# A change to a kernel

A Trainium2 kernel in raw Bass for eight cores. Each change is traced through the code before it is run; then its result is given, and at the end why.

## The inputs

From the reference program:

~~~python
D_MODEL = 1024
BATCH = 8
SEQ = 2048
DEPTH = 1
DEC_BATCH = 32
DEC_SEQ = 1
PAST_LEN = 16384
PAGE_SIZE = 128
RET_HEADS = 8
RET_DK = 64
RET_DV = 128
RET_CHUNK = 128
ROPE_BASE = 10000.0
ATT_WINDOWS = (128, 512, 2048)
ATT_DILATIONS = (1, 4, 16)
ATT_GROUPS = 3
ATT_HEADS_PER_GROUP = 4
ATT_HEADS = ATT_GROUPS * ATT_HEADS_PER_GROUP
ATT_HD = 128
REL_BUCKETS = 32
REL_MAX_DIST = 2048
D_FF = 4 * D_MODEL
D_PLE = 256
NORM_EPS = 1e-6
RET_QK_W = RET_HEADS * RET_DK
RET_V_W = RET_HEADS * RET_DV
ATT_W = ATT_HEADS * ATT_HD
ATT_OUT_W = ATT_HEADS_PER_GROUP * ATT_HD
IN_SPLITS = (RET_QK_W, RET_QK_W, RET_V_W, RET_V_W, ATT_W, ATT_W, ATT_W, D_MODEL, D_MODEL)
N_IN = sum(IN_SPLITS)
kernel_name = "retention_dilated_swa_hybrid_step"
def setup_inputs(seed: int = 0) -> dict:
    key = jax.random.key(seed)
    ks = iter(jax.random.split(key, 40))
    f32 = jnp.float32
    def nrm(shape, scale):
        return jax.random.normal(next(ks), shape, f32) * scale
    def gain(shape):
        return 1.0 + 0.05 * jax.random.normal(next(ks), shape, f32)
    out = {
        "x_prompt": nrm((BATCH, SEQ, D_MODEL), 1.0),
        "x_sample": nrm((DEC_BATCH, DEC_SEQ, D_MODEL), 1.0),
        "state_ret": nrm((DEPTH, DEC_BATCH, RET_HEADS, RET_DK, RET_DV), 0.5),
    }
    for w in ATT_WINDOWS:
        lb = min(w, PAST_LEN)
        out["cache_k_w%d" % w] = nrm((DEPTH, DEC_BATCH, lb, ATT_HEADS_PER_GROUP, ATT_HD), 1.0)
        out["cache_v_w%d" % w] = nrm((DEPTH, DEC_BATCH, lb, ATT_HEADS_PER_GROUP, ATT_HD), 1.0)
    out.update({
        "p_prompt": nrm((DEPTH, BATCH, SEQ, D_PLE), 1.0),
        "p_sample": nrm((DEPTH, DEC_BATCH, DEC_SEQ, D_PLE), 1.0),
        "ln1_g": gain((DEPTH, D_MODEL)),
        "w_in": nrm((DEPTH, D_MODEL, N_IN), D_MODEL ** -0.5),
        "ret_gn_g": gain((DEPTH, RET_V_W)),
        "w_ret_br": nrm((DEPTH, RET_V_W, D_MODEL), RET_V_W ** -0.5),
        "w_att_br": nrm((DEPTH, ATT_OUT_W, D_MODEL), ATT_OUT_W ** -0.5),
        "w_out": nrm((DEPTH, D_MODEL, D_MODEL), D_MODEL ** -0.5),
        "ln2_g": gain((DEPTH, D_MODEL)),
        "w_up": nrm((DEPTH, D_MODEL, D_FF), D_MODEL ** -0.5),
        "w_down": nrm((DEPTH, D_FF, D_MODEL), D_FF ** -0.5),
        "w_ple": nrm((DEPTH, D_PLE, D_MODEL), D_PLE ** -0.5),
        "w_ple_gate": nrm((DEPTH, D_MODEL, D_MODEL), D_MODEL ** -0.5),
        "rel_bias": nrm((REL_BUCKETS, ATT_HEADS), 0.5),
        "lnf_g": gain((D_MODEL,)),
    })
    return out
~~~

## The kernel

This version passes the check below. Parts that the changes do not touch are left out, as marked.

~~~python
import math
import numpy as np
import ml_dtypes
import concourse.bass as bass
import concourse.mybir as mybir
from concourse.bass_utils import run_bass_kernel_spmd
F32 = mybir.dt.float32
BF16 = mybir.dt.bfloat16
AF = mybir.ActivationFunctionType
ALU = mybir.AluOpType
AX = mybir.AxisListType
S = 2048
# ... lines 13 to 44 left out
    def at(self, *key):
        if self.known is None:
            return None, 0
        name, value = self.known[key]
        return self.lines[name], value
# ... lines 50 to 53 left out
    def wait_ge(self, signal, value):
        if signal is not None and self.passed.get(signal.name, 0) < value:
            self.engine.wait_ge(signal.sem, value)
            self.passed[signal.name] = value
# ... lines 58 to 64 left out
def build_once(known):
    nc = bass.Bass("TRN2", target_bir_lowering=False)
    board = Board(nc, known)
    at = board.at
# ... lines 69 to 116 left out
    T, A, V, G, Y = nc.tensor, nc.scalar, nc.vector, nc.gpsimd, nc.sync
# ... lines 118 to 127 left out
    ps = nc.psum_tensor("psum", [128, 8, 512], F32).__enter__()
# ... lines 129 to 142 left out
    OB = OSC + 6144
# ... lines 144 to 158 left out
    identf = cfa("identf")
# ... lines 160 to 182 left out
    pe_mix = board.line("pe_mix")
# ... lines 184 to 186 left out
    act_cmb = board.line("act_cmb")
# ... lines 188 to 194 left out
    dve_smp = board.line("dve_smp")
# ... lines 196 to 212 left out
    def copy_caches(n):
        for _ in range(n):
            if d2d:
                to, of = d2d.pop(0)
                A.dma_start(out=to, in_=of).then_inc(*d2d_done("d2d", by=16))
# ... lines 218 to 222 left out
    bank_of = {}
    turn = {"g": 0}
    def gbank(key, *ends):
        b = turn["g"] % 3
        turn["g"] += 1
        claim(b, *ends)
        bank_of[key] = b
        return b
# ... lines 231 to 260 left out
        if it[0] in ("v", "smV"):
# ... lines 262 to 289 left out
    bias = views("bias", OB, 256, F32, 3)
    smq = views("smq", OSM, 512, F32, 2)
    smk = views("smk", OSM + 4096, 512, F32, 2)
    smx = smq[0]
# ... lines 294 to 296 left out
    sc_s = sm[:, 96:144]
    dd = sm[:, 144:192]
    ssm = sm[:, 192:196]
    ee = sm[:, 200:248]
    pT_s = view("pT_s", OB + 2048, 48, F32)
# ... lines 302 to 337 left out
    def qk_item(n):
        h, i = n // 20, n % 20
        if i >= 16:
# ... lines 341 to 347 stand in the diff
        EXTRA[8 + t // 2] += [("v", 2, t)]
    TURN_AFTER = {("k2", t + 1): t for t in range(15)}
    TURN_AFTER["v", 2, 0] = 15
# ... lines 351 to 357 stand in the diff
        FIRST.append(("v", 0, t))
        if t % 4 == 3:
            FIRST += [("v", 1, t - 3 + i) for i in range(4)] + ([qk_item(t - 3 + i) for i in range(4)] if t < 8 else [])
# ... lines 361 to 372 left out
    def is_staged(it):
        return it[0] in ("smK", "smV", "smA", "smQ", "kc0", "kc1") or rows_out(it) is not None
# ... lines 375 to 378 left out
    for i, it in enumerate(STAGED):
        KV_BUF[it] = 0 if it[0] in ("smA", "smQ", "kc0", "kc1") else i % 4
# ... lines 381 to 408 left out
    qsT = view("qsT", OSS + 12288, 512, F32)
    view_hpad = view("hpad", OSS + 14336, 1024, BF16)
# ... lines 411 to 418 stand in the diff
    mixT = view("mixT", OW, 8 * NT, BF16).rearrange("p (k n) -> p k n", k=8)
    T1OFF = [OSS, OV0, OV0 + 6144]
# ... lines 421 to 549 left out
    def pe_gather(h):
        b = gbank(("gth", h), ("own", h))
        pe.wait_ge(*at("pm"))
        pe.wait_ge(*at("ex", h))
        for i in range(2):
            T.matmul(ps[:, b, 16 * i:16 * (i + 1)], lhsT=ex0[:, 128 * i:128 * (i + 1)], rhs=in16, start=True, stop=True)
        T.matmul(ps[:, b, 32:160], lhsT=to_wide, rhs=ex1, start=True, stop=True).then_inc(*pe_tr("gth", h))
    def pe_weights(h):
# ... lines 558 to 560 left out
        T.matmul(ps[:, b, 16:80], lhsT=to_four, rhs=ey1, start=True, stop=True).then_inc(*pe_tr("wp", h))
# ... lines 562 to 624 left out
    def pe_ret_turn(c, i):
# ... lines 626 to 630 left out
        ins.then_inc(*pe_mix("qkTp", c))
    def pe_ret_scores(c, i):
# ... lines 633 to 641 left out
        ins.then_inc(*pe_mix("rsco", c))
    def pe_ret_update(c, i):
# ... lines 644 to 650 left out
        ins.then_inc(*pe_mix("upd", c))
    def pe_ret_out(c, i):
# ... lines 653 to 663 left out
        for h in range(8):
            pr_ = h // 2
            m = mT[(2 * i + h % 2) % 3].rearrange("p (a n) -> p a n", a=4)
            ins = T.matmul(ps[:, 6 + h % 2, 128 * pr_:128 * (pr_ + 1)], lhsT=m[:, pr_, :],
                           rhs=rv[i % 2][:, 128 * h:128 * (h + 1)], start=(c == 0), stop=True, skip_group_check=True)
        ins.then_inc(*pe_mix("out", c))
    def pe_new_turn():
        pe.wait_ge(*at("radd", 16, 0))
        claim(3, ("qsTe",))
        for a in range(4):
            ins = T.transpose(out=ps[:, 3, 128 * a:128 * (a + 1)], in_=rt[0][:, 128 * a:128 * (a + 1)], identity=identf)
        ins.then_inc(*pe_mix("qsTp"))
    def pe_new_update(pr_, i):
# ... lines 677 to 680 left out
        for b in range(4):
            for e2 in range(2):
                h = 2 * pr_ + e2
                ins = T.matmul(ps[64 * e2:64 * e2 + 64, ub, 128 * b:128 * (b + 1)],
                               lhsT=kmsk[:, 512 * b + 64 * h:512 * b + 64 * (h + 1)],
                               rhs=rv[i % 2][:, 128 * h:128 * (h + 1)], start=True, stop=True)
        ins.then_inc(*pe_mix("nupd", pr_))
    def pe_new_out():
# ... lines 689 to 692 left out
        for pr_ in range(4):
            for e2 in range(2):
                for b in range(4):
                    ins = T.matmul(ps[32 * b:32 * b + 32, 6 + e2, 128 * pr_:128 * (pr_ + 1)],
# ... lines 697 to 699 left out
        ins.then_inc(*pe_mix("out", 16))
    def pe_ret_back(c, i):
        pe.wait_ge(*at("ro", c))
        claim(3, ("retT", c))
# ... lines 704 to 709 stand in the diff
        for g in range(3):
            pe.wait_ge(*at("vrow", g, b))
        for h in range(4):
            for g in range(3):
                c = 16 * g + 4 * b + h
                ins = T.matmul(ps[:, bi, h:h + 1], lhsT=(smk[0], smk[1], smq[1])[g][:, 128 * h:128 * (h + 1)], rhs=pT_s[:, c:c + 1],
                               start=(g == 0), stop=(g == 2))
        ins.then_inc(*pe_mix("smvp", b))
    def pe_program():
        def tables():
# ... lines 720 to 722 left out
            for g in range(3):
                b = gbank(("tv", g), ("tv", g))
                T.matmul(ps[0:4, b, 0:383], lhsT=rbx[0:33, 4 * g:4 * g + 4], rhs=ohg[:, 383 * g:383 * (g + 1)],
                         start=True, stop=True).then_inc(*pe_gemm("tvp", g))
                b = gbank(("bs", g), ("bs", g))
                T.matmul(ps[:, b, 0:4], lhsT=ohs[:, 128 * g:128 * (g + 1)], rhs=rbx[0:33, 4 * g:4 * g + 4],
                         start=True, stop=True).then_inc(*pe_gemm("bsp", g))
            b = gbank(("gc",), ("gc",))
            pe.wait_ge(*at("g8"))
            T.transpose(out=ps[:, b, 0:8], in_=g8, identity=identf[0:8, 0:8]).then_inc(*pe_gemm("gcp"))
        def turn_x(t):
# ... lines 734 to 736 left out
            for k in range(8):
                i = T.transpose(out=bankbf(5 + t % 3)[:, k * 128:k * 128 + rows], in_=hb[t % 2][0:rows, k * 128:(k + 1) * 128],
                                identity=identb[0:rows, 0:rows])
# ... lines 740 to 742 left out
        for i in range(2):
            b = gbank(("gt", i), ("gt", i))
            T.matmul(bank(b), lhsT=ones, rhs=(grow, grow2)[i], start=True, stop=True).then_inc(*pe_gemm("gtp", i))
# ... lines 746 to 749 left out
        for it in FIRST:
# ... lines 751 to 754 left out
            pe_project(it)
            if it == ("v", 0, 1):
                tables()
# ... lines 758 to 766 stand in the diff
            h, x_ = value_step(s)
            if h is not None and h < 3 and x_ < 16:
                pe_turn(h, x_)
# ... lines 770 to 773 left out
            for it in EXTRA[s]:
                pe_project(it)
                if it in TURN_AFTER:
# ... lines 777 to 783 stand in the diff
        for i in range(-1, NCH):
            c = SEQ[i] if i >= 0 else None
            n = SEQ[i + 1] if i + 1 < NCH else None
# ... lines 787 to 806 stand in the diff
                pe_ret_gemm(n, 3)
            if c == 16:
                pe_new_update(0, i)
# ... lines 810 to 836 left out
        for f in range(8):
            wgr, wga, wrb = t1v[f % 3]
            for bi, (t0, w) in enumerate(NBLK):
# ... lines 840 to 863 left out
        def turn_h(t):
# ... lines 865 to 867 left out
            for k in range(8):
                ins = T.transpose(out=bankbf(6 + t % 2)[:, k * 128:k * 128 + rows], in_=h2[t % 2][0:rows, k * 128:(k + 1) * 128],
                                  identity=identb[0:rows, 0:rows])
# ... lines 871 to 910 left out
        for t in range(18):
            if t >= 1:
# ... lines 913 to 915 left out
                for k in range(8):
                    ins = T.transpose(out=bankbf(7)[:, k * 128:k * 128 + rows], in_=x2b[(t - 1) % 2][0:rows, k * 128:(k + 1) * 128],
                                      identity=identb[0:rows, 0:rows])
# ... lines 919 to 950 left out
    def act_project(it):
        kind = it[0]
        src = bank(bank_of[it])
        if kind in ("q", "k"):
# ... lines 955 to 971 left out
            A.copy(out=dst, in_=src).then_inc(*act_ev("ev", *it))
        elif kind == "v":
# ... lines 974 to 977 left out
            A.copy(out=vb[g][:, t, :], in_=src).then_inc(*act_ev("ev", *it))
        elif kind in ("smV", "smK", "smA", "smQ"):
# ... lines 980 to 984 left out
            if KV_PREV[it]:
                act.wait_ge(*at("kvo", *KV_PREV[it]))
            A.copy(out=kvst[KV_BUF[it]][0:4, 0:w], in_=src[0:4, 0:w]).then_inc(*act_ev("ev", *it))
    def act_turn_k2(t):
        act.wait_ge(*at("ktp", t))
        A.copy(out=kT4[:, :, 128 * t:128 * (t + 1)],
               in_=bankbf(bank_of["ktp", t])[:, 0:512].rearrange("p (h n) -> p h n", h=4)).then_inc(*act_ev("ktT", t))
    def act_probs(u):
# ... lines 993 to 999 left out
        for t, c, nk in segs(u)[0]:
            ins = A.activation(out=probs(u)[:, c:c + nk], in_=sc[u % 3][:, c:c + nk], func=AF.Exp,
                               bias=st[:, t:t + 1], accum_out=st[:, 16 + t:17 + t])
        ins.then_inc(*act_exp("exp", u))
    def act_turned(h, x_):
# ... lines 1005 to 1011 left out
        A.copy(out=pT[x_ % 2][:, 0:n], in_=bankbf(turn_bank(u))[:, 0:n]).then_inc(*act_pt("pte", u))
        if x_ < 4:
            act.wait_ge(*at("av", h - 1, 3))
            A.copy(out=pTw[:, 512 * x_:512 * (x_ + 1)], in_=bankbf(turn_bank(u))[:, 512:1024]).then_inc(*act_pt("pte", u + 16))
    def act_program():
        def square(t):
# ... lines 1018 to 1021 left out
            A.activation(out=jk[t % 2][0:rows, :], in_=xt[t % NX][0:rows, :], func=AF.Square,
                         accum_out=st0[t % 4][0:rows, 0:1]).then_inc(*act_sq("sq", t))
        def turned(t):
            rows = rows_of(t)
            act.wait_ge(*at("tr", t))
            A.copy(out=hT[:, :, 128 * t:128 * t + rows],
                   in_=bankbf(5 + t % 3).rearrange("p (k c) -> p k c", k=8)[:, :, 0:rows]).then_inc(*act_ev("hT", t))
        def tables():
            for g in range(3):
                act.wait_ge(*at("tvp", g))
                A.copy(out=tv[:, 383 * g:383 * (g + 1)], in_=ps[0:4, bank_of["tv", g], 0:383]).then_inc(*act_ev("tv", g))
                act.wait_ge(*at("bsp", g))
                A.copy(out=bs[:, 4 * g:4 * g + 4], in_=ps[:, bank_of["bs", g], 0:4]).then_inc(*act_ev("bs", g))
            act.wait_ge(*at("gcp"))
            A.copy(out=gcol, in_=ps[:, bank_of["gc", ], 0:8]).then_inc(*act_ev("gc"))
        A.dma_start(out=grow, in_=ln1g[0:1, 0:512]).then_inc(*c_gt("gr", by=16))
        A.dma_start(out=grow2, in_=ln1g[0:1, 512:1024]).then_inc(*c_gt("gr", by=16))
        for i in range(2):
            act.wait_ge(*at("gtp", i))
            A.copy(out=gt1[:, 512 * i:512 * (i + 1)], in_=bank(bank_of["gt", i])).then_inc(*act_ev("gt", i))
# ... lines 1042 to 1047 left out
        for it in FIRST:
# ... lines 1049 to 1059 left out
        for s in range(NIT):
            if s % 20 == 2 and 20 < s < 100:
                h = s // 20 - 1
                act.wait_ge(*at("dd", h))
                A.activation(out=ee, in_=dd, func=AF.Exp).then_inc(*act_cmb("ee", h))
# ... lines 1065 to 1070 stand in the diff
                act_project(qk_item(s + LEAD))
            for it in EXTRA[s]:
# ... lines 1073 to 1081 stand in the diff
            p = SEQ[i - 1] if i >= 1 else None
            if i == -1:
                act.wait_ge(*at("qkTp", n))
                A.copy(out=qkT[0], in_=bankbf(3)).then_inc(*act_mix("qkTe", n))
# ... lines 1086 to 1095 left out
            if c is not None and c < 15:
# ... lines 1097 to 1099 left out
                A.copy(out=Sb[c % 2], in_=S32).then_inc(*act_mix("Sb", c))
# ... lines 1101 to 1104 left out
            if n == 16:
                act.wait_ge(*at("qsTp"))
                A.copy(out=qsT, in_=bank(3)).then_inc(*act_mix("qsTe"))
            elif n is not None and i >= 0:
                act.wait_ge(*at("qkTp", n))
                A.copy(out=qkT[(i + 1) % 2], in_=bankbf(3)).then_inc(*act_mix("qkTe", n))
        act_ret_apply(15, NCH - 1)
        for f in range(8):
            for bi, (t0, w) in enumerate(NBLK):
                for j in range(2):
# ... lines 1115 to 1119 left out
                    A.activation(out=sg[n % 4][:, 0:w], in_=ps[:, bank_of["br", f, bi, j], 0:w],
# ... lines 1121 to 1128 left out
        for t in range(17):
# ... lines 1130 to 1133 left out
            A.activation(out=h2[t % 2][0:rows, :], in_=x1[t][0:rows, :], func=AF.Square,
                         accum_out=st2[t % 4][0:rows, 0:1]).then_inc(*act_sq("sq2", t))
# ... lines 1136 to 1138 left out
        for j in range(8):
            for fi in range(4):
                for bi, (t0, w) in enumerate(NBLK):
# ... lines 1142 to 1148 left out
                    A.activation(out=rl[nu % 4][:, 0:w], in_=ps[:, nu % 4, 0:w], func=AF.Relu).then_inc(*act_up("rl", j, fi, bi))
# ... lines 1150 to 1153 left out
        def squared(t):
# ... lines 1155 to 1158 left out
            A.activation(out=jk3[t % 2][0:rows, :], in_=x1[t][0:rows, :], func=AF.Square,
                         accum_out=st3[t % 4][0:rows, 0:1]).then_inc(*act_sq("sq3", t))
        ng = 0
        for t in range(18):
# ... lines 1163 to 1169 left out
            if t < 17:
# ... lines 1171 to 1174 left out
                A.copy(out=x2b[t % 2][0:rows, :], in_=x1[t][0:rows, :]).then_inc(*act_fin("x2b", t))
# ... lines 1176 to 1188 left out
    def act_ret_v(c, i, j):
# ... lines 1190 to 1192 left out
        A.copy(out=rv[i % 2][:, 512 * (j - 2):512 * (j - 1)], in_=bank(bank_of["rg", c, j])).then_inc(*act_mix("rvv", c, j))
# ... lines 1194 to 1197 left out
        A.activation(out=gs[i % 3][:, 512 * (j - 4):512 * (j - 3)], in_=bank(bank_of["rg", c, j]),
                     func=AF.Silu).then_inc(*act_mix("silu", c, j))
    def act_ret_raw(c, i):
# ... lines 1201 to 1204 left out
        for e2 in range(2):
            A.copy(out=raw4[:, :, e2, :], in_=bank(6 + e2).rearrange("p (a n) -> p a n", a=4)).then_inc(*act_mix("raw", c, e2))
# ... lines 1207 to 1214 left out
    def act_ret_back(c):
        act.wait_ge(*at("rTp", c))
        src = bankbf(3).rearrange("p (k c) -> p k c", k=8)
        if c < 16:
            A.copy(out=retT[:, :, 128 * c:128 * c + 128], in_=src).then_inc(*act_mix("retT", c))
        else:
            A.copy(out=retT[:, :, 2048:2052], in_=src[:, :, 0:128:32]).then_inc(*act_mix("retT", c))
    def dve_staged(it):
        if it[0] in ("v", "k2") and is_staged(it):
# ... lines 1224 to 1228 left out
        elif it[0] in ("kc0", "kc1"):
# ... lines 1230 to 1234 left out
        if KV_PREV[it]:
            dve.wait_ge(*at("kvo", *KV_PREV[it]))
        V.tensor_copy(out=kvst[KV_BUF[it]][:, 0:w], in_=bank(bank_of[it])[:, 0:w]).then_inc(*dve_ev("st", *it))
    def dve_scores(u):
# ... lines 1239 to 1241 left out
        dve.wait_ge(*at("bias", g, h))
# ... lines 1243 to 1245 left out
        for t, k, nk, c in runs(u):
            ins = V.scalar_tensor_tensor(out=sc[u % 3][:, c:c + k * nk].rearrange("p (i k) -> p i k", i=k),
                                         in0=ps[:, 3 + u % 2, c:c + k * nk].rearrange("p (i k) -> p i k", i=k), scalar=scale,
                                         in1=bias[g][:, 0:nk][:, ::-1].unsqueeze(1).broadcast_to([128, k, nk]), op0=ALU.mult, op1=ALU.add)
# ... lines 1250 to 1254 left out
        for t, k, nk, c in runs(u):
            ins = V.tensor_reduce(out=st[:, t:t + k], in_=sc[u % 3][:, c:c + k * nk].rearrange("p (i k) -> p i k", i=k),
                                  axis=AX.X, op=ALU.max, negate=True)
# ... lines 1258 to 1266 left out
        V.tensor_copy(out=pT[x_ % 2][:, 0:n], in_=bankbf(turn_bank(u))[:, 0:n]).then_inc(*dve_pt("pte", u))
# ... lines 1268 to 1272 left out
        dve.wait_ge(*at("av", h, blk))
        V.tensor_copy(out=attT[:, h, 512 * blk:512 * (blk + 1)], in_=bank(6 + blk % 2)).then_inc(*dve_ev("att", h, blk))
    def dve_spread(h):
# ... lines 1276 to 1282 stand in the diff
                        in0=st[:, 32:64].rearrange("p (m r) -> p m r", r=4).unsqueeze(2).broadcast_to([128, 8, 4, 4]),
                        in1=in4.unsqueeze(1).unsqueeze(3).broadcast_to([128, 8, 4, 4]), op=ALU.mult).then_inc(*dve_cmb("ex", h))
    def dve_merge1(h):
        nm2 = stat[h % 2][:, 64:80]
        b = bank_of["gth", h]
        dve.wait_ge(*at("gth", h))
        V.tensor_copy(out=ml[:, 0:32], in_=ps[:, b, 0:32])
        V.tensor_tensor(out=own.rearrange("p (s c a) -> p s a c", s=2, a=4),
                        in0=ps[:, b, 32:160].rearrange("p (s a c) -> p s a c", s=2, a=4),
                        in1=by32.unsqueeze(1).unsqueeze(3).broadcast_to([128, 2, 4, 16]), op=ALU.mult).then_inc(*dve_cmb("own", h))
        dve.wait_ge(*at("own", h))
        V.tensor_tensor(out=Nm, in0=ml[:, 0:16], in1=nm2, op=ALU.min)
        V.tensor_reduce(out=ml[:, 32:64], in_=own.rearrange("p (m a) -> p m a", a=4), axis=AX.X, op=ALU.add).then_inc(*dve_cmb("n1", h))
        dve.wait_ge(*at("n1", h))
        V.tensor_tensor(out=Nm, in0=Nm, in1=ml[:, 32:48], op=ALU.min).then_inc(*dve_cmb("n2", h))
# ... lines 1298 to 1300 left out
        V.tensor_tensor(out=dd[:, 0:32].rearrange("p (g t) -> p g t", g=2), in0=Nm.unsqueeze(1).broadcast_to([128, 2, 16]),
                        in1=ml.rearrange("p (g s t) -> p g s t", g=2, s=2)[:, :, 0, :], op=ALU.subtract)
        V.tensor_tensor(out=dd[:, 32:48], in0=Nm, in1=nm2, op=ALU.subtract).then_inc(*dve_cmb("dd", h))
    def dve_merge2(h):
        dve.wait_ge(*at("ee", h))
        V.tensor_tensor(out=dd[:, 0:32].rearrange("p (g t) -> p g t", g=2), in0=ee[:, 0:32].rearrange("p (g t) -> p g t", g=2),
                        in1=ml.rearrange("p (g s t) -> p g s t", g=2, s=2)[:, :, 1, :], op=ALU.mult)
        V.tensor_tensor(out=dd[:, 32:48], in0=ee[:, 32:48], in1=stat[h % 2][:, 80:96], op=ALU.mult).then_inc(*dve_cmb("dw", h))
        dve.wait_ge(*at("dw", h))
        V.tensor_reduce(out=Nm, in_=dd.rearrange("p (g i) -> p i g", g=3), axis=AX.X, op=ALU.add).then_inc(*dve_cmb("dn_", h))
        dve.wait_ge(*at("dn_", h))
        V.reciprocal(out=Nm, in_=Nm).then_inc(*dve_cmb("rc", h))
        if h:
            dve.wait_ge(*at("scl", 20 * (h - 1) + 19))
        dve.wait_ge(*at("rc", h))
        V.tensor_tensor(out=ml[:, 0:32].rearrange("p (g t) -> p g t", g=2), in0=ee[:, 0:32].rearrange("p (g t) -> p g t", g=2),
                        in1=Nm.unsqueeze(1).broadcast_to([128, 2, 16]), op=ALU.mult)
        V.tensor_tensor(out=wst[:, 32:48], in0=ee[:, 32:48], in1=Nm, op=ALU.mult).then_inc(*dve_cmb("w2", h))
        dve.wait_ge(*at("w2", h))
        V.tensor_tensor(out=ey0.rearrange("p (j i) -> p j i", j=8), in0=ml[:, 0:16].unsqueeze(1).broadcast_to([128, 8, 16]),
                        in1=in8.unsqueeze(2).broadcast_to([128, 8, 16]), op=ALU.mult)
        V.tensor_tensor(out=ey1.rearrange("p (a c) -> p a c", a=4), in0=ml[:, 16:32].unsqueeze(1).broadcast_to([128, 4, 16]),
                        in1=by32.unsqueeze(2).broadcast_to([128, 4, 16]), op=ALU.mult).then_inc(*dve_cmb("ey", h))
    def dve_weights(h):
# ... lines 1325 to 1328 left out
        V.tensor_copy(out=wst[:, 0:16], in_=ps[:, b, 0:16])
        V.tensor_tensor(out=own[:, 0:64].rearrange("p (a r i) -> p a i r", a=4, i=4),
                        in0=ps[:, b, 16:80].rearrange("p (a i r) -> p a i r", a=4, i=4),
                        in1=in4.unsqueeze(1).unsqueeze(3).broadcast_to([128, 4, 4, 4]), op=ALU.mult).then_inc(*dve_cmb("wx", h))
        dve.wait_ge(*at("wx", h))
        V.tensor_reduce(out=wst[:, 16:32], in_=own[:, 0:64].rearrange("p (t i) -> p t i", i=4), axis=AX.X,
                        op=ALU.add).then_inc(*dve_cmb("w", h))
    def dve_scale(u):
# ... lines 1337 to 1339 left out
        for t, c, nk in segs(u)[0]:
            p = probs(u)[:, c:c + nk]
            ins = V.tensor_scalar(out=p, in0=p, scalar1=wst[:, 16 * g + t:16 * g + t + 1], scalar2=None, op0=ALU.mult)
        ins.then_inc(*dve_scl("scl", u))
    def dve_new_scores(n):
        h, g = n // 3, n % 3
        dve.wait_ge(*at("sm1", n))
        V.tensor_reduce(out=sc_s[:, 16 * g + h:16 * g + 16:4], in_=smq[n % 2].rearrange("p (b e) -> p b e", b=4), axis=AX.X,
                        op=ALU.add).then_inc(*dve_smp("sm2", n))
        if h == 3:
            v = sc_s[:, 16 * g:16 * g + 16].rearrange("p (b h) -> p b h", b=4)
            dve.wait_ge(*at("sm2", n))
            dve.wait_ge(*at("bs", 2))
            V.scalar_tensor_tensor(out=v, in0=v, scalar=scale, in1=bs[:, 4 * g:4 * g + 4].unsqueeze(1).broadcast_to([128, 4, 4]),
                                   op0=ALU.mult, op1=ALU.add).then_inc(*(dve_smp("ssd") if g == 2 else dve_smp("ssg", g)))
    def dve_program():
        V.memset(ones, 1.0).then_inc(*dve_h("ones"))
        V.memset(rbx, 1.0).then_inc(*dve_h("rb1"))
        def scaled(t):
# ... lines 1359 to 1363 left out
            V.scalar_tensor_tensor(out=hb[t % 2][0:rows, :], in0=xt[t % NX][0:rows, :], scalar=st0[t % 4][0:rows, 2:3],
                                   in1=gt1[0:rows, :], op0=ALU.mult, op1=ALU.mult).then_inc(*dve_h("h", t))
        for t in range(17):
            scaled(t)
        for it in FIRST:
            dve_staged(it)
# ... lines 1370 to 1375 stand in the diff
            if h == 3 and x_ < 16:
                dve_scale(20 * h + x_)
                if x_ < 4:
                    dve_scale(20 * h + x_ + 16)
# ... lines 1380 to 1387 stand in the diff
                dve_staged(it)
            h, x_ = value_step(s - 1)
            if h is not None and x_ >= 4 and x_ % 4 == 0:
# ... lines 1391 to 1414 stand in the diff
        for i in range(-1, NCH):
            c = SEQ[i] if i >= 0 else None
# ... lines 1417 to 1424 left out
            if c == 16:
                for b in range(4):
                    dve.wait_ge(*at("radd", 16, 1))
                    ins = V.tensor_scalar(out=kmsk[:, 512 * b:512 * (b + 1)], in0=qkr[i % 2][:, 512:1024], scalar1=bd[:, b:b + 1],
                                          scalar2=None, op0=ALU.mult)
                ins.then_inc(*dve_mix("kmsk"))
                for pr_ in range(4):
                    dve.wait_ge(*at("nupd", pr_))
                    dve.wait_ge(*at("ssin"))
                    V.scalar_tensor_tensor(out=S_s[:, pr_], in0=S_s[:, pr_], scalar=gam1[:, pr_:pr_ + 1],
                                           in1=bank(su_of[16, pr_]).rearrange("p (b v) -> p b v", b=4), op0=ALU.mult,
                                           op1=ALU.add).then_inc(*dve_mix("Ss", pr_))
            elif c is not None:
                for e2 in range(2):
# ... lines 1439 to 1443 left out
                    V.tensor_tensor(out=mT[(2 * i + e2) % 3].rearrange("p (a n) -> p a n", a=4),
                                    in0=bank(su_of[c][e2]).rearrange("p (a n) -> p a n", a=4), in1=mask[:, e2],
                                    op=ALU.mult).then_inc(*dve_mix("mT", c, e2))
# ... lines 1447 to 1462 left out
            if 0 <= i < 4:
                dve.wait_ge(*at("smvp", i))
                V.tensor_copy(out=attT[:, :, 2048 + i:2049 + i], in_=ps[:, bank_of["smv", i], 0:4].unsqueeze(2)).then_inc(*dve_smp("smv", i))
        def fold(f):
# ... lines 1467 to 1470 left out
            V.tensor_tensor(out=t1v[f % 3][2], in0=rbv[f % 2], in1=gcol.unsqueeze(2).broadcast_to([128, 8, 128]),
                            op=ALU.mult).then_inc(*dve_ev("fold", f))
        fold(0)
        for f in range(8):
            for bi, (t0, w) in enumerate(NBLK):
# ... lines 1476 to 1481 left out
                V.tensor_tensor(out=m1[:, 0:w], in0=ps[:, bank_of["br", f, bi, 2], 0:w], in1=sg[(2 * n) % 4][:, 0:w],
                                op=ALU.mult).then_inc(*dve_up("m1", f, bi))
                dve.wait_ge(*at("s2", f, bi))
                dve.wait_ge(*at("br", f, bi, 3))
                V.tensor_tensor(out=m2[:, 0:w], in0=ps[:, bank_of["br", f, bi, 3], 0:w], in1=sg[(2 * n + 1) % 4][:, 0:w],
                                op=ALU.mult).then_inc(*dve_up("m2", f, bi))
# ... lines 1488 to 1491 left out
        def scaled2(t):
# ... lines 1493 to 1495 left out
            V.scalar_tensor_tensor(out=h2[t % 2][0:rows, :], in0=x1[t][0:rows, :], scalar=st2[t % 4][0:rows, 2:3],
                                   in1=ln2b[0:rows, :], op0=ALU.mult, op1=ALU.mult).then_inc(*dve_h("h2", t))
# ... lines 1498 to 1508 left out
        def add_down(j, t):
            rows = rows_of(t)
            for hf in range(2):
# ... lines 1512 to 1515 left out
                V.tensor_tensor(out=xv, in0=ps[0:rows, bank_of["dn", j, t, hf], :], in1=xv, op=ALU.add).then_inc(*dve_dn("dadd", j, t, hf))
        nu = 0
        for j in range(8):
            for fi in range(4):
                for bi, (t0, w) in enumerate(NBLK):
# ... lines 1521 to 1523 left out
                    V.tensor_tensor(out=rT[j % 2][:, fi, t0:t0 + w], in0=ps[:, nu % 4, 0:w], in1=rl[nu % 4][:, 0:w],
                                    op=ALU.mult).then_inc(*dve_up("um", j, fi, bi))
# ... lines 1526 to 1529 left out
        def last_norm(t):
# ... lines 1531 to 1533 left out
            V.scalar_tensor_tensor(out=x1[t][0:rows, :], in0=x1[t][0:rows, :], scalar=st3[t % 4][0:rows, 2:3],
                                   in1=lnfb[0:rows, :], op0=ALU.mult, op1=ALU.mult).then_inc(*dve_h("yv", t))
        ng = 0
        for t in range(18):
# ... lines 1538 to 1541 left out
            if t >= 1:
                u = t - 1
                rows = rows_of(u)
                for hf in range(2):
# ... lines 1546 to 1550 left out
                    V.tensor_tensor(out=s_[0:rows, :], in0=ps[0:rows, bank_of["pl", u, hf], :], in1=s_[0:rows, :],
                                    op=ALU.mult).then_inc(*dve_fin("gm", u, hf))
# ... lines 1553 to 1557 left out
    def dve_ret_rope(c, i, j):
# ... lines 1559 to 1576 left out
        V.tensor_tensor(out=a, in0=s4, in1=ct, op=ALU.mult)
        V.tensor_tensor(out=b, in0=s4[:, :, ::-1, :], in1=st, op=ALU.mult).then_inc(*dve_mix("rope", c, j))
    def dve_ret_stats(c, i):
# ... lines 1580 to 1590 left out
        V.tensor_tensor(out=df, in0=st[:, :, 1], in1=st[:, :, 4], op=ALU.subtract)
        V.tensor_tensor(out=ms, in0=st[:, :, 1], in1=st[:, :, 4], op=ALU.add)
        if c < 16:
            V.scalar_tensor_tensor(out=tt, in0=st[:, :, 2], scalar=1.0 / 128, in1=gE, op0=ALU.mult, op1=ALU.add).then_inc(*dve_mix("t1", c))
        else:
            V.tensor_scalar(out=tt, in0=st[:, :, 2], scalar1=1.0 / 128, scalar2=EPS, op0=ALU.mult, op1=ALU.add).then_inc(*dve_mix("t1", c))
        dve.wait_ge(*at("t1", c))
        V.tensor_tensor(out=df, in0=df, in1=df, op=ALU.mult)
        V.scalar_tensor_tensor(out=tt, in0=st[:, :, 5], scalar=1.0 / 128, in1=tt, op0=ALU.mult, op1=ALU.add).then_inc(*dve_mix("t2", c))
        dve.wait_ge(*at("t2", c))
        V.scalar_tensor_tensor(out=tt, in0=df, scalar=0.25, in1=tt, op0=ALU.mult, op1=ALU.add).then_inc(*dve_mix("t3", c))
        dve.wait_ge(*at("pow", c))
        V.scalar_tensor_tensor(out=nb, in0=ms, scalar=-0.5, in1=rs, op0=ALU.mult, op1=ALU.mult).then_inc(*dve_mix("nb", c))
    def pool_rstd(key, src, s, rows):
        pool.wait_ge(*at(*src))
        G.tensor_scalar(out=s[0:rows, 1:2], in0=s[0:rows, 0:1], scalar1=1.0 / D, scalar2=EPS,
                        op0=ALU.mult, op1=ALU.add).then_inc(*pool_rs("p", *key))
# ... lines 1608 to 1618 left out
    def pool_new_product(n):
        pool.wait_ge(*at("smq", n))
        pool.wait_ge(*at("krow", n))
        G.tensor_tensor(out=smq[n % 2], in0=smq[n % 2], in1=smk[n % 2], op=ALU.mult).then_inc(*pool_rs("sm1", n))
# ... lines 1623 to 1628 left out
    def pool_program():
# ... lines 1630 to 1634 left out
        def load_ret(j):
            G.dma_start(out=wr[j], in_=w_ret[j]).then_inc(*wr_in[j]("wr", j, by=16))
# ... lines 1637 to 1656 left out
        for s in range(NIT):
# ... lines 1658 to 1662 left out
            for n in range(12):
                if s == NEW_AT[n]:
                    pool_new_product(n)
            if s in ROPE:
                c, j = ROPE[s]
                pool_ret_add(c, c, j)
# ... lines 1669 to 1676 stand in the diff
                load_head(3)
            if s == 54:
                pool.wait_ge(*at("g", *qk_item(59)))
                load_ret(0)
            if s == 75:
                pool.wait_ge(*at("g", *qk_item(79)))
# ... lines 1683 to 1689 stand in the diff
            m = SEQ[i + 2] if 0 <= i < NCH - 2 else None
            p = SEQ[i - 1] if i >= 1 else None
            if p is not None:
# ... lines 1693 to 1759 left out
    def pool_ret_gate(c, i):
# ... lines 1761 to 1764 left out
        G.tensor_tensor(out=ro[i % 2], in0=raw[i % 2], in1=gs[i % 3], op=ALU.mult).then_inc(*pool_mix("ro", c))
    def sp_staged(it):
# ... lines 1767 to 1770 left out
        if it[0] in ("v", "k2", "kc0", "kc1"):
            sp.wait_ge(*at("st", *it))
            if it[0] == "kc1":
                Y.dma_start(out=kp[1].rearrange("(p r) c -> p r c", r=4)[:, :, 128 * it[1]:128 * (it[1] + 1)],
                            in_=st.rearrange("p (r c) -> p r c", r=4)).then_inc(*kv("kvo", *it, by=16))
            elif it[0] == "kc0":
                Y.dma_start(out=kp[0][:, 128 * it[1]:128 * (it[1] + 1)], in_=st[:, 0:128]).then_inc(*kv("kvo", *it, by=16))
            else:
                Y.dma_start(out=rows_out(it), in_=st).then_inc(*kv("kvo", *it, by=16))
            return
        sp.wait_ge(*at("ev", *it))
        if it[0] in ("smV", "smK"):
            g = it[1]
            Y.dma_start(out=(vs if it[0] == "smV" else ks)[g][:, WINS[g] - 1, :], in_=st[0:4, :]).then_inc(*kv("kvo", *it, by=16))
            return
        hs = slice(128 * it[1], 128 * (it[1] + 1))
        if it[0] == "smQ":
            Y.dma_start(out=qscr[2][:, hs], in_=st[0:4, 0:128]).then_inc(*kv("kvo", *it, by=16))
        else:
            for i, to in enumerate((qscr[0], ks[0][:, WINS[0] - 1, :], qscr[1], ks[1][:, WINS[1] - 1, :])):
                Y.dma_start(out=to[:, hs], in_=st[0:4, 128 * i:128 * (i + 1)]).then_inc(*kv("kvo", *it, by=16))
    def sp_bias(g, h):
# ... lines 1793 to 1796 left out
        Y.dma_start(out=bias[g], in_=src).then_inc(*bias_in[g]("bias", g, h, by=16))
    def sp_new_first(n):
# ... lines 1799 to 1802 left out
        sp.wait_ge(*at("kvo", "smQ" if g == 2 else "smA", h))
# ... lines 1804 to 1810 left out
        sp.wait_ge(*(at("kvo", "smK", 2) if g == 2 else at("kvo", "smA", h)))
# ... lines 1812 to 1814 left out
    def sp_new_values(b):
        bufs = (smk[0], smk[1], smq[1])
        land = (smk_in[0], smk_in[1], smq_in[1])
        if b:
            sp.wait_ge(*at("smvp", b - 1))
        else:
            sp.wait_ge(*at("sm2", 11))
        for g in range(3):
            for lo, hi in ((16, 128), (1, 16)):
                Y.dma_start(out=bufs[g][lo:hi, :], in_=cv[g][b, DILS[g] * lo:DILS[g] * (hi - 1) + 1:DILS[g], :]).then_inc(
                    *land[g]("vrest", g, b, by=16))
            sp.wait_ge(*at("kvo", "smV", g))
            Y.dma_start(out=bufs[g][0:1, :], in_=vs[g][b, WINS[g] - 1:WINS[g], :]).then_inc(*land[g]("vrow", g, b, by=16))
    def sp_program():
# ... lines 1829 to 1851 left out
        for it in FIRST:
            sp_staged(it)
        for s in range(NIT):
# ... lines 1855 to 1857 left out
                for i, g in ((12, 0), (14, 1), (18, 2)):
                    if s % 20 == i and s // 20 < 3:
                        sp_bias(g, s // 20 + 1)
# ... lines 1861 to 1866 stand in the diff
            if s == 83:
                sp.wait_ge(*at("rope", 0, 1))
# ... lines 1869 to 1875 stand in the diff
                Y.dma_start(out=kt, in_=rk_d[SEQ[i + 3], :, :]).then_inc(*kt_in("kt", SEQ[i + 3], by=16))
            if 0 <= i < 3:
                sp_new_values(i + 1)
# ... lines 1879 to 2051 left out
~~~

## The check

Each version is built for the chip and then run in the instruction-level simulator with its race detector on. The run must end, and the outputs must be finite and agree with the reference within bounds. A version can fail by a data race, a semaphore race, a deadlock, NaN or inf, wrong values, a read of memory that it has not written, or a refusal by the build. The simulator fills memory that was never written with NaN and refuses most reads of bytes that still belong to an earlier tile. The race detector takes semaphore waits and drains, with what follows from them, as order. Queue order serves between TensorE's matmuls and transposes, except in the row-tile case below; on another engine it does not order a compute instruction's write after an earlier compute instruction's read, whatever the distance. It also counts as data races, when nothing orders them, two engines on one PSUM bank and 32-partition quadrant, reads included; two matmuls from different row tiles of one tiling mode into one bank and quadrant; and two Pool instructions in which different Q7 cores both read or both write the same 16 partitions, the cores being counted from each operand's start partition. A wait on an engine's compute instruction covers its earlier compute instructions. Most reads of SBUF or PSUM bytes last written under another tensor's name are refused, padding included.

## Change 1, to the kernel above

~~~diff
--- before.py
+++ after.py
@@ -341,7 +341,7 @@
             return ("q", 2, h, i - 16)
         return (("q", "k")[i % 2], i % 4 // 2, h, i // 4)
     LEAD = 6
-    NEW_AT = [20 * h + (27 if h == 0 else 15) + 3 * g for h in range(4) for g in range(3)]
+    NEW_AT = [20 * h + (27 if h == 0 else 10) + 3 * g for h in range(4) for g in range(3)]
     EXTRA = [[] for _ in range(NIT)]
     for t in range(16):
         EXTRA[t // 2] += [("k2", t)]
@@ -351,7 +351,7 @@
     EXTRA[8] += [("smK", 2)]
     EXTRA[16] += [("smV", 2)]
     for h in range(4):
-        for i, it in enumerate((("kc1", h), ("smA", h), ("kc0", h), ("smQ", h))):
+        for i, it in enumerate((("smA", h), ("smQ", h), ("kc1", h), ("kc0", h))):
             EXTRA[20 * h + (16 + i if h == 0 else 3 + 3 * i)].append(it)
     FIRST = []
     for t in range(16):
@@ -411,8 +411,8 @@
     hpad = view_hpad.rearrange("p (k n) -> p k n", k=8)
     rst = [sm[:, 128 * i:128 * i + 112] for i in range(2)]
     SEQ = [0, 1, 2, 3, 4, 5, 16] + list(range(6, 16))
-    EARLY = {81: (0, 0), 82: (0, 1), 83: (1, 0), 84: (1, 1)}
-    ROPE = {82: (0, 0), 84: (0, 1), 92: (1, 0), 94: (1, 1)}
+    EARLY = {81: (0, 0), 83: (0, 1), 88: (1, 0), 90: (1, 1)}
+    ROPE = {85: (0, 0), 87: (0, 1), 93: (1, 0), 95: (1, 1)}
     NCH = 17
     c_mk, c_g8, c_stp, c_sts, c_ss = [board.line("c_" + n) for n in ("mk", "g8", "stp", "sts", "ss")]
     kt_in = board.line("kt_in")
@@ -704,6 +704,18 @@
         for h in range(8):
             ins = T.transpose(out=bankbf(3)[:, 128 * h:128 * (h + 1)], in_=ro[i % 2][:, 128 * h:128 * (h + 1)], identity=identb)
         ins.then_inc(*pe_mix("rTp", c))
+    def pe_new_stats():
+        pe.wait_ge(*at("ssd"))
+        b = gbank(("smp_t",), ("smm",), ("sme",))
+        for g in range(3):
+            ins = T.transpose(out=ps[0:16, b, 128 * g:128 * (g + 1)], in_=sc_s[:, 16 * g:16 * g + 16], identity=identf)
+        ins.then_inc(*pe_mix("smp_t"))
+    def pe_new_probs():
+        pe.wait_ge(*at("smw"))
+        b = gbank(("smp_u",), ("smt",))
+        for g in range(3):
+            ins = T.transpose(out=ps[:, b, 16 * g:16 * g + 16], in_=smx[0:16, 128 * g:128 * (g + 1)], identity=identf[0:16, 0:16])
+        ins.then_inc(*pe_mix("smp_u"))
     def pe_new_values(b):
         bi = gbank(("smv", b), ("smv", b))
         pe.wait_ge(*at("smt"))
@@ -758,9 +770,15 @@
         pe_scores(0)
         pe_scores(1)
         for s in range(NIT):
+            if s == 80:
+                pe_gather(3)
             h, x_ = value_step(s)
             if h == 3 and x_ < 16:
                 pe_turn(h, x_)
+            if s == 92:
+                pe_new_stats()
+            if s == 97:
+                pe_new_probs()
             h, x_ = value_step(s - 1)
             if h is not None:
                 pe_values(h, x_)
@@ -777,7 +795,7 @@
                     pe_turn_k2(TURN_AFTER[it])
             if s in EARLY:
                 pe_ret_gemm(*EARLY[s])
-            if s % 20 == 0 and 0 < s < 100:
+            if s in (20, 40, 60):
                 pe_gather(s // 20 - 1)
             if s % 20 == 2 and 20 < s < 100:
                 pe_weights(s // 20 - 1)
@@ -787,20 +805,9 @@
             m = SEQ[i + 2] if 0 <= i < NCH - 2 else None
             p = SEQ[i - 1] if i >= 1 else None
             if i == -1:
-                pe.wait_ge(*at("ssd"))
-                b = gbank(("smp_t",), ("smx",))
-                for g in range(3):
-                    ins = T.transpose(out=ps[0:16, b, 128 * g:128 * (g + 1)], in_=sc_s[:, 16 * g:16 * g + 16], identity=identf)
-                ins.then_inc(*pe_mix("smp_t"))
                 pe_ret_turn(n, 0)
             if n is not None:
                 pe_ret_gemm(n, 2)
-            if i == -1:
-                pe.wait_ge(*at("smw"))
-                b = gbank(("smp_u",), ("smt",))
-                for g in range(3):
-                    ins = T.transpose(out=ps[:, b, 16 * g:16 * g + 16], in_=smx[0:16, 128 * g:128 * (g + 1)], identity=identf[0:16, 0:16])
-                ins.then_inc(*pe_mix("smp_u"))
             if c is not None and c != 16:
                 pe_ret_scores(c, i)
             if n is not None:
@@ -1065,6 +1072,10 @@
             h, x_ = value_step(s)
             if h == 3 and x_ < 16:
                 act_turned(h, x_)
+            if s == 93:
+                act.wait_ge(*at("smm"))
+                A.activation(out=smx[0:16, 0:384], in_=ps[0:16, bank_of["smp_t", ], 0:384], func=AF.Exp, bias=ssm[0:16, 0:1],
+                             accum_out=ssm[0:16, 1:2]).then_inc(*act_cmb("sme"))
             if s + 2 < NU:
                 act_probs(s + 2)
             if 8 <= s + LEAD < NU:
@@ -1073,9 +1084,6 @@
                 act_project(it)
                 if it in TURN_AFTER:
                     act_turn_k2(TURN_AFTER[it])
-        act.wait_ge(*at("smm"))
-        A.activation(out=smx[0:16, 0:384], in_=ps[0:16, bank_of["smp_t", ], 0:384], func=AF.Exp, bias=ssm[0:16, 0:1],
-                     accum_out=ssm[0:16, 1:2]).then_inc(*act_cmb("sme"))
         for i in range(-1, NCH):
             c = SEQ[i] if i >= 0 else None
             n = SEQ[i + 1] if i + 1 < NCH else None
@@ -1276,7 +1284,7 @@
         st = stat[h % 2]
         dve.wait_ge(*at("pm"))
         dve.wait_ge(*at("exp", 20 * h + 19))
-        dve.wait_ge(*at("kvo", "smQ", h))
+        dve.wait_ge(*at("kvo", "kc0", h))
         V.tensor_tensor(out=ex0.rearrange("p (m j) -> p m j", j=8), in0=st[:, 0:32].unsqueeze(2).broadcast_to([128, 32, 8]),
                         in1=by16.unsqueeze(1).broadcast_to([128, 32, 8]), op=ALU.mult)
         V.tensor_tensor(out=ex1.rearrange("p (m i r) -> p m i r", i=4, r=4),
@@ -1370,6 +1378,10 @@
         dve_scores(0)
         dve_scores(1)
         for s in range(NIT):
+            if s % 20 == 0 and 0 < s < 100:
+                dve_spread(s // 20 - 1)
+            if s == 82:
+                dve_merge2(3)
             if s % 20 == 3 and 20 < s < 100:
                 dve_weights(s // 20 - 1)
             h, x_ = value_step(s + 1)
@@ -1380,8 +1392,6 @@
             h, x_ = value_step(s)
             if h is not None and h < 3 and x_ < 16:
                 dve_turned(h, x_)
-            if s % 20 == 0 and 0 < s < 100:
-                dve_spread(s // 20 - 1)
             if s + 2 < NU:
                 dve_scores(s + 2)
             for it in EXTRA[s]:
@@ -1391,24 +1401,27 @@
                 dve_att(h, x_ // 4 - 1)
             if s % 20 == 1 and 20 < s < 100:
                 dve_merge1(s // 20 - 1)
-            if s % 20 == 2 and 20 < s < 100:
+            if s in (22, 42, 62):
                 dve_merge2(s // 20 - 1)
+            if s == 93:
+                dve.wait_ge(*at("smp_t"))
+                V.tensor_reduce(out=ssm[0:16, 0:1], in_=ps[0:16, bank_of["smp_t", ], 0:384], axis=AX.X, op=ALU.max,
+                                negate=True).then_inc(*dve_smp("smm"))
+            if s == 95:
+                dve.wait_ge(*at("sme"))
+                V.reciprocal(out=ssm[0:16, 2:3], in_=ssm[0:16, 1:2]).then_inc(*dve_smp("smx"))
+                dve.wait_ge(*at("smx"))
+                V.tensor_scalar(out=smx[0:16, 0:384], in0=smx[0:16, 0:384], scalar1=ssm[0:16, 2:3], scalar2=None,
+                                op0=ALU.mult).then_inc(*dve_smp("smw"))
+            if s == 98:
+                dve.wait_ge(*at("smp_u"))
+                V.tensor_copy(out=pT_s, in_=ps[:, bank_of["smp_u", ], 0:48]).then_inc(*dve_smp("smt"))
             if s in ROPE:
                 c, j = ROPE[s]
                 dve_ret_rope(c, c, j)
             for n in range(12):
                 if s == NEW_AT[n] + 2:
                     dve_new_scores(n)
-        dve.wait_ge(*at("smp_t"))
-        V.tensor_reduce(out=ssm[0:16, 0:1], in_=ps[0:16, bank_of["smp_t", ], 0:384], axis=AX.X, op=ALU.max,
-                        negate=True).then_inc(*dve_smp("smm"))
-        dve.wait_ge(*at("sme"))
-        V.reciprocal(out=ssm[0:16, 2:3], in_=ssm[0:16, 1:2]).then_inc(*dve_smp("smx"))
-        dve.wait_ge(*at("smx"))
-        V.tensor_scalar(out=smx[0:16, 0:384], in0=smx[0:16, 0:384], scalar1=ssm[0:16, 2:3], scalar2=None,
-                        op0=ALU.mult).then_inc(*dve_smp("smw"))
-        dve.wait_ge(*at("smp_u"))
-        V.tensor_copy(out=pT_s, in_=ps[:, bank_of["smp_u", ], 0:48]).then_inc(*dve_smp("smt"))
         for k in range(4):
             dve.wait_ge(*at("kvo", *kv_last[k]))
         V.memset(S32, 0.0).then_inc(*dve_mix("S0"))
@@ -1669,8 +1682,8 @@
             for it in EXTRA[s]:
                 if it[0] == "k2" or it[:2] == ("v", 2):
                     pool_cast(it)
-            if s == 20:
-                pool.wait_ge(*at("g", "smQ", 0))
+            if s == 24:
+                pool.wait_ge(*at("g", "kc0", 0))
                 load_head(2)
             if s == 35:
                 pool.wait_ge(*at("g", *qk_item(39)))
@@ -1683,7 +1696,10 @@
                 load_ret(1)
             if s == 80:
                 pool.wait_ge(*at("sco", 79))
-                for j in range(2, 6):
+                for j in range(2, 4):
+                    load_ret(j)
+            if s == 88:
+                for j in range(4, 6):
                     load_ret(j)
         for i in range(-1, NCH):
             c = SEQ[i] if i >= 0 else None
@@ -1861,6 +1877,8 @@
             for n in range(12):
                 if s == NEW_AT[n] - 4:
                     sp_new_first(n)
+            if s == 79:
+                sp_new_values(0)
             if s == 75:
                 sp.wait_ge(*at("g", *qk_item(79)))
                 Y.dma_start(out=kt, in_=rk_d[SEQ[0], :, :]).then_inc(*kt_in("kt", SEQ[0], by=16))
@@ -1869,7 +1887,6 @@
                 Y.dma_start(out=kt, in_=rk_d[SEQ[1], :, :]).then_inc(*kt_in("kt", SEQ[1], by=16))
         sp.wait_ge(*at("av", 3, 3))
         Y.dma_start(out=mask, in_=mk_d[:, :].rearrange("p (e a n) -> p e a n", e=2, a=4)).then_inc(*c_mk("mk", by=16))
-        sp_new_values(0)
         for i in range(-1, NCH):
             if i + 3 < NCH:
                 sp.wait_ge(*at("rope", SEQ[i + 2], 1))
~~~

### Trace

1. Hunks in order.
 - `NEW_AT`: base for h ≥ 1 goes from 15 to 10; it steers Pool products, DVE scores and SP loads on `smq[n % 2]`, `smk[n % 2]`.
 - `EXTRA`: order per head becomes smA, smQ, kc1, kc0, all in `kvst[0]`.
 - `EARLY`/`ROPE`: new steps.
 - PE: `pe_new_stats`/`pe_new_probs` become functions called at s = 92 and 97; the claim gains `("smm",)`, `("sme",)` in place of `("smx",)`; `pe_gather(3)` opens step 80.
 - ACT: the softmax exp moves to s = 93.
 - DVE: `dve_spread` opens its step and waits `kvo kc0`; `dve_merge2(3)` opens step 82; softmax pieces go to 93, 95, 98.
 - Pool: `load_head(2)` at s = 24 behind `g kc0 0`; `load_ret` is split over 80 and 88.
 - SP: `sp_new_values(0)` moves to s = 79.

2. `NEW_AT` by hand. Before: h=0 gives 27, 30, 33; h=1 gives 35, 38, 41; h=2 gives 55, 58, 61; h=3 gives 75, 78, 81. After: h=0 gives 27, 30, 33; h=1 gives 30, 33, 36; h=2 gives 50, 53, 56; h=3 gives 70, 73, 76. The list used to rise strictly with n. Now n=1 and n=3 share step 30, and n=2 and n=4 share step 33. With `for n in range(12): if s == NEW_AT[n]`, every engine runs 0, 1, 3, 2, 4, 5.

3. The resulting queue orders:
 - SP, `s == NEW_AT[n] - 4`: step 23 n=0; step 26 n=1 then n=3; step 29 n=2 then n=4; step 32 n=5.
 - Pool: step 27 n=0; step 30 n=1, n=3; step 33 n=2, n=4.
 - DVE, `NEW_AT[n] + 2`: step 29 n=0; step 32 n=1, n=3; step 35 n=2, n=4.

4. Is SP able to issue n=3 at step 26? n=1 and n=3 both use buffer 1. The product is written in place, `out=smq[n % 2]`, and is read by the reduce in `dve_new_scores`, which signals `sm2`. The start of `sp_new_first` is left out, so its reuse wait is unseen. The load of n=3 overwrites `smq[1]`, which DVE reads for n=1, so the load needs an order after `sm2 1`. In the version that passes, the same reuse by n-2 was race-free, and no printed line between `sm2 n-2` and the load of n supplies that order elsewhere. A wait on `sm2` of n-2 inside the function is therefore what the printed data flow calls for. With it, SP stops at step 26 until DVE has executed `sm2 1`, which stands at the end of DVE step 32.

5. What does DVE need from SP before the end of step 32? New staging steps for h=1, from `EXTRA[3 + 3 * i + 20 * h]`: smA at 23, smQ at 26, kc1 at 29, kc0 at 32. All have `KV_BUF[it] = 0`. The printed EXTRA entries for v and k2 end at step 15, so the predecessor of kc0 1 in buffer 0 is kc1 1.
 DVE step 29: `dve_staged(("kc1", 1))` waits `kvo smQ 1`, a store belonging to SP step 26.
 DVE step 32: `dve_staged(("kc0", 1))` executes `dve.wait_ge(*at("kvo", *KV_PREV[it]))`, the completion of the kc1 1 store. In the DVE loop `for it in EXTRA[s]: dve_staged(it)` comes before `for n in range(12): if s == NEW_AT[n] + 2: dve_new_scores(n)`, so this wait precedes `sm2 1`.

6. When does SP issue the kc1 1 store? `sp_staged` first waits `st kc1 1`, made by DVE at step 29. The SP call inside the loop lies in left-out lines, but it goes by EXTRA[s] as on the other engines, so the store belongs to SP step 29, after step 26's `sp_new_first(3)`. SP runs its program in order, and a wait in its stream holds everything behind it.
 The cycle: SP at `sp_new_first(3)` waits for `sm2 1`; DVE at step 32 waits for the kc1 1 store before it reaches `sm2 1`; that store is behind SP's wait.

7. Is there an escape? `sm2 1` could arrive early only if DVE ran it before kc0's staging; DVE's order is fixed. The kc1 store could go earlier only if SP staged it at or before step 26, but it needs DVE step 29, and DVE's `sm2 1` also needs `sm1 1` from Pool step 30. Pool itself is not blocked: the loads of n=1 were issued ahead of n=3. The old numbers had no such cycle: n=3 was loaded at SP step 31, waiting on DVE step 32; kc0 1 was staged at 29 and its predecessor smA 1 at 26, and smQ 1 at step 32 is an ACT copy whose predecessor's store belongs to SP step 29, ahead of 31.

8. If the reuse wait were absent, the n=3 load would overwrite `smq[1]` and `smk[1]` while n=1 is still being multiplied and reduced, a data race. The wait is the likelier, since the passing version must order this reuse.

9. Scratch shared with `kvst[0]`: the first writer after head 0's merge is now ACT's smA 1 at step 23 instead of DVE's kc1. Is it ordered after `dve_weights(0)`? ACT reaches it after `act_probs(25)`, whose bias `st` comes from the max reduce that DVE issues in step 23 after `dve_weights(0)`. PE reads of `ey0`, `ey1` stand before the smA matmul in TensorE order. The data dependence closes the question, with the wait itself in left-out lines.

10. Pool: `load_head(2)` behind `g kc0 0` follows the last head-0 extra (smA 16, smQ 17, kc1 18, kc0 19), and head 2's first projection is at PE step 34 with LEAD 6. The order holds.

11. Softmax: PE 92 transposes after `ssd` (DVE step 78, from NEW_AT[11] = 76); DVE 93 reduces, ACT 93 exponentiates after `smm`, DVE 95 scales, PE 97 transposes after `smw`, DVE 98 copies. The bank has two readers, ACT and DVE, separated by the `smm` wait. The claim names both ends, `smm` and `sme`. `smx` is `smq[0]`; `sp_new_values(0)` writes `smk[0]`, `smk[1]`, `smq[1]` and not `smq[0]`, after `sm2 11`. That chain holds on printed lines.

12. Weighing: the softmax move and the staging permutation hold where visible. The overlap of heads 0 and 1 in `NEW_AT` puts n=3 ahead of n=2 and makes SP wait at step 26 for a DVE instruction of step 32, while DVE step 32 first waits for a store that SP issues at step 29. This occurs on every schedule, early in the run. One unseen link is the reuse wait at the head of `sp_new_first`; without it a race takes its place. The forecast is a deadlock.

Verdict before the run: it deadlocks (chance of passing: 4 in 100).

### Result

The version deadlocked.

~~~text
DeadlockException: Deadlock detected!
simulate(): machine quiescent with 5 timeline(s) still parked — deadlock:
  Core 0: DVE waits for PE, PE waits for PL, PL waits for SP, SP waits for DVE.
  Core 0: DVE is stuck at I-13265 (EventSemaphore, just before kernel.py:1275): pe_pt (Sem148) is 7 and must be >= 8. PE I-1898 (Matmult, kernel.py:571) would add 1, but comes 4 instructions after I-1894, where PE is stuck; 56 more instructions would add to it.
  Core 0: PE is stuck at I-1894 (EventSemaphore, just before kernel.py:571): pool_rs (Sem165) is 79 and must be >= 81. PL I-16494 (TensorTensor, kernel.py:1635) would add 1, but comes 2 instructions after I-16492, where PL is stuck; 143 more instructions would add to it.
  Core 0: PL is stuck at I-16492 (EventSemaphore, just before kernel.py:1635): smq_in1 (Sem141) is 16 and must be >= 32. SP I-17107 (DMACopy, kernel.py:1821) would add 16, but comes 2 instructions after I-17105, where SP is stuck; 16 more instructions would add to it.
  Core 0: SP is stuck at I-17105 (EventSemaphore, just before kernel.py:1821): dve_smp (Sem162) is 1 and must be >= 2. DVE I-13277 (TensorReduce, kernel.py:1355) would add 1, but comes 12 instructions after I-13265, where DVE is stuck; 21 more instructions would add to it.
  Core 0: ACT is stuck at I-10983 (EventSemaphore, just before kernel.py:1008): dve_sc (Sem158) is 68 and must be >= 70. DVE I-13270 (TensorScalarPtr, kernel.py:1255) would add 1, but comes 5 instructions after I-13265, where DVE is stuck; 91 more instructions would add to it.
~~~

## Trying a fix

Steps 2 to 4 found the fault: new `NEW_AT` makes SP wait at n=3 for `sm2 1` (`dve_smp` 2). The message closes it through Pool's n=3 product (`smq_in1` 32), `pool_rs` 81 and `pe_pt` 8, not step 6's store. Starting head 1 at 35 restores order and cures both.

~~~diff
--- before.py
+++ after.py
@@ -342,5 +342,5 @@
         return (("q", "k")[i % 2], i % 4 // 2, h, i // 4)
     LEAD = 6
-    NEW_AT = [20 * h + (27 if h == 0 else 10) + 3 * g for h in range(4) for g in range(3)]
+    NEW_AT = [20 * h + (27, 15, 10, 10)[h] + 3 * g for h in range(4) for g in range(3)]
     EXTRA = [[] for _ in range(NIT)]
     for t in range(16):
~~~

The list becomes 27, 30, 33, 35, 38, 41, 50, 53, 56, 70, 73, 76, rising throughout. SP loads n=3 at step 31, after the kc1 1 store of step 29 that DVE step 32 needs; heads 2 and 3 keep their earlier start, with n=8 and n=11 waiting only one DVE step ahead. `sm2 11` stays at DVE step 78, before `sp_new_values(0)`. The remaining risk is a race in the moved softmax or scratch that the deadlock hid. Chance of passing: 77 in 100.

The patched version passed the check.

The patch cures the fault and keeps the rest of the change, but gives up head 1's earlier start, back at 35; the check confirms this, though the patched version was not run on a chip. In the forecast, "n=8 and n=11 waiting only one DVE step ahead" is false: their loads, at SP steps 52 and 72, wait for DVE instructions of those same steps. The reuse wait at the head of `sp_new_first` stands in left-out lines; it was inferred, and the message shows SP stopped at it.

## Why change 1 failed

The deciding rule, from the code and the message: every engine runs its stream in order, so a blocked wait holds all that follows. Before the change the row steps rose strictly, and a reuse wait reached at most one step forward, past nothing that DVE still needed. The waits can never be met, so by the code a chip would hang too (not run).

The trace in hindsight. The forecast was right, and the root was reached in steps 2 to 4. Step 4 inferred the reuse wait, whose lines are left out; the message confirms it and settles step 8's alternative. Step 7 is false at "Pool itself is not blocked": Pool stood at row 3's product. Step 6's return edge, "DVE at step 32 waits for the kc1 1 store", follows from the printed order but is not the one met, since DVE stopped earlier, through PE and Pool. Step 9 rests on left-out lines; the patched version keeps that staging and passed, which bears out its conclusion.

To carry over. When a schedule table for double-buffered rows is shifted for some rows only, list it in full and check that each row's load step lies after the step that releases the same buffer two rows before; otherwise, in the same step too, follow what the releasing engine needs meanwhile from the engines held behind that load.
